# A change to a kernel

A Trainium2 kernel in Tile. Each change is traced through the code before it is run; then its result is given, and at the end why.

## The inputs

From the reference program:

~~~python
D_MODEL = 1024
BATCH = 1
SEQ = 1024
DEPTH = 1
N_META = 16
D_MIX = D_MODEL
D_HYENA = D_MIX // 2
D_HGRN = D_MIX - D_HYENA
HYENA_ORDER = 2
SHORT_CONV = 3
FILTER_EMB = 33
FILTER_BANDS = (FILTER_EMB - 1) // 2
FILTER_HIDDEN = 64
DECAY_TARGET = 1e-2
FAST_DECAY_PCT = 0.3
SLOW_DECAY_PCT = 1.5
HGRN_HEAD_DIM = 128
HGRN_HEADS = D_HGRN // HGRN_HEAD_DIM
CHUNK = 64
N_GROUPS = 8
EXPERTS_PER_GROUP = 8
N_EXPERTS = N_GROUPS * EXPERTS_PER_GROUP
TOP_K = 2
D_EXPERT = D_MODEL // 2
MOE_BLOCK = 128
D_HYENA_PROJ = (HYENA_ORDER + 1) * D_HYENA
D_HGRN_PROJ = 5 * D_HGRN
D_IN_PROJ = D_HYENA_PROJ + D_HGRN_PROJ
EPS = 1e-6
kernel_name = 'hymba_hyena_hgrn2_hmoe_encoder'
_drawn_inputs = setup_inputs
def setup_inputs(seed: int = 0) -> dict:
    key = jax.random.key(seed)
    ks = jax.random.split(key, 25)
    def nrm(k, shape, scale):
        return scale * jax.random.normal(k, shape, jnp.float32)
    return {
        'x': nrm(ks[0], (BATCH, SEQ, D_MODEL), 1.0),
        'meta_tokens': nrm(ks[1], (N_META, D_MODEL), 1.0),
        'w_in': nrm(ks[2], (DEPTH, D_MODEL, D_IN_PROJ), D_MODEL ** -0.5),
        'conv_w': nrm(ks[3], (DEPTH, SHORT_CONV, D_HYENA_PROJ), SHORT_CONV ** -0.5),
        'conv_b': nrm(ks[4], (DEPTH, D_HYENA_PROJ), 0.01),
        'filt_w1': nrm(ks[5], (DEPTH, FILTER_EMB, FILTER_HIDDEN), FILTER_EMB ** -0.5),
        'filt_b1': nrm(ks[6], (DEPTH, FILTER_HIDDEN), 0.1),
        'filt_w2': nrm(ks[7], (DEPTH, FILTER_HIDDEN, FILTER_HIDDEN), FILTER_HIDDEN ** -0.5),
        'filt_b2': nrm(ks[8], (DEPTH, FILTER_HIDDEN), 0.1),
        'filt_w3': nrm(ks[9], (DEPTH, FILTER_HIDDEN, 2 * HYENA_ORDER * D_HYENA), 0.02),
        'filt_freq': 1.0 + nrm(ks[10], (DEPTH, FILTER_HIDDEN), 0.01),
        'filt_skip': nrm(ks[11], (DEPTH, HYENA_ORDER, D_HYENA), 1.0),
        'hyena_norm': 1.0 + nrm(ks[12], (DEPTH, D_HYENA), 0.01),
        'lb_fwd': nrm(ks[13], (DEPTH + 1, D_HGRN), 0.1),
        'lb_bwd': nrm(ks[14], (DEPTH + 1, D_HGRN), 0.1),
        'hgrn_norm': 1.0 + nrm(ks[15], (DEPTH, D_HGRN), 0.01),
        'w_out': nrm(ks[16], (DEPTH, D_MIX, D_MODEL), D_MIX ** -0.5),
        'norm_mix': 1.0 + nrm(ks[17], (DEPTH, D_MODEL), 0.01),
        'norm_ffn': 1.0 + nrm(ks[18], (DEPTH, D_MODEL), 0.01),
        'w_router_group': nrm(ks[19], (DEPTH, D_MODEL, N_GROUPS), D_MODEL ** -0.5),
        'w_router_expert': nrm(ks[20], (DEPTH, D_MODEL, N_GROUPS, EXPERTS_PER_GROUP), D_MODEL ** -0.5),
        'w_gate': nrm(ks[21], (DEPTH, N_EXPERTS, D_MODEL, D_EXPERT), D_MODEL ** -0.5),
        'w_up': nrm(ks[22], (DEPTH, N_EXPERTS, D_MODEL, D_EXPERT), D_MODEL ** -0.5),
        'w_down': nrm(ks[23], (DEPTH, N_EXPERTS, D_EXPERT, D_MODEL), D_EXPERT ** -0.5),
        'norm_final': 1.0 + nrm(ks[24], (D_MODEL,), 0.01),
    }
def setup_inputs(seed=0):
    import zlib
    import numpy as np
    out = dict(_drawn_inputs(seed))
    spreads = {}
    factors = {'filt_freq': 4.538,
     'hyena_norm': 6.187,
     'lb_fwd': 8.0,
     'lb_bwd': 8.0,
     'hgrn_norm': 6.88,
     'norm_mix': 3.395,
     'norm_ffn': 5.099,
     'norm_final': 32.537,
     'conv_b': 2.882}
    for name, (base, spread) in spreads.items():
        noise = np.random.default_rng([zlib.crc32(name.encode()), seed]).standard_normal(out[name].shape)
        drawn = base * np.exp(spread * noise) if base else spread * noise
        out[name] = __import__('jax').numpy.asarray(drawn.astype(out[name].dtype))
    for name, factor in factors.items():
        out[name] = (out[name] * factor).astype(out[name].dtype)
    return out
~~~

## The kernel

This version passes the check below. Parts that the changes do not touch are left out, as marked.

~~~python
import math
import numpy as np
from contextlib import ExitStack
import concourse.bass as bass
import concourse.bacc as bacc
import concourse.tile as tile
from concourse import mybir
from concourse.masks import make_identity
from concourse.bass_utils import run_bass_kernel_spmd
F32 = mybir.dt.float32
F32R = mybir.dt.float32r
BF16 = mybir.dt.bfloat16
# ... lines 13 to 18 left out
DRAM = bass.MemoryType.DRAM
P = 128
SEQ = 1024
META = 16
L = SEQ + META
D = 1024
KT = D // P
DH = 512
NF = 2048
N1 = 8
NR = 128
NE2 = 2 * META - 1
HC = 256
# ... lines 32 to 37 left out
def constants():
# ... lines 39 to 41 left out
    tabm = np.zeros((128, N1, 2, 32), np.float32)
    for n1 in range(N1):
# ... lines 44 to 66 left out
    fold = np.zeros((4, 32, META), np.float32)
    fold[:, :META] = np.eye(META)
    fold = fold.reshape(128, META)
    zt = np.ascontiguousarray(zf.T)
# ... lines 71 to 79 left out
def setup(tc, ctx, I):
    nc = tc.nc
    e = Env()
    e.tc, e.nc, e.I = tc, nc, I
    cst = ctx.enter_context(tc.tile_pool(name="cst", bufs=1))
    e.cst = cst
    e.dr = ctx.enter_context(tc.tile_pool(name="dr", bufs=1, space=DRAM))
    e.ident = cst.tile([P, P], F32, name="ident")
    make_identity(nc, e.ident)
    return e
def rsqrt(e, pool, ss, n):
    nc = e.nc
    p, w = ss.shape
    x = pool.tile([p, w], F32, name="rqx")
    y = pool.tile([p, w], F32, name="rqy")
    t = pool.tile([p, w], F32, name="rqt")
    nc.vector.tensor_scalar(x, ss, 1.0 / n, EPS, op0=ALU.mult, op1=ALU.add)
    yi = y.bitcast(I32)
    nc.vector.tensor_scalar(yi, x.bitcast(I32), 1, None, op0=ALU.logical_shift_right)
    nc.vector.tensor_scalar(yi, yi, -1.0, float(0x5F3759DF), op0=ALU.mult, op1=ALU.add)
    for _ in range(3):
        nc.vector.tensor_mul(t, x, y)
        nc.vector.tensor_mul(t, t, y)
        nc.vector.tensor_scalar(t, t, -0.5, 1.5, op0=ALU.mult, op1=ALU.add)
        nc.vector.tensor_mul(y, y, t)
    return y
def channel_vectors(e, ps):
    nc, I = e.nc, e.I
    rows = e.cst.tile([P, P], F32, name="cvrows")
    nc.vector.memset(rows, 0.0)
    e.cvi = {}
    at = 0
    for name, src in (
        ("conv_w", I["conv_w"][0].rearrange("j (b c) -> (j b) c", c=P)),
        ("conv_b", I["conv_b"][0].rearrange("(b c) -> b c", c=P)),
        ("norm_mix", I["norm_mix"][0].rearrange("(b c) -> b c", c=P)),
        ("lb_fwd", I["lb_fwd"].rearrange("r (b c) -> (r b) c", c=P)),
        ("lb_bwd", I["lb_bwd"].rearrange("r (b c) -> (r b) c", c=P)),
        ("hgrn_norm", I["hgrn_norm"][0].rearrange("(b c) -> b c", c=P)),
        ("hyena_norm", I["hyena_norm"][0].rearrange("(b c) -> b c", c=P)),
        ("norm_ffn", I["norm_ffn"][0].rearrange("(b c) -> b c", c=P)),
    ):
        n = src.shape[0]
        nc.sync.dma_start(rows[at:at + n, :], src)
        e.cvi[name] = at
        at += n
    pt = ps.tile([P, 512], F32, name="t")
    nc.tensor.transpose(pt[:, :P], rows, e.ident)
    e.cv = e.cst.tile([P, P], F32, name="cv")
    nc.vector.tensor_copy(e.cv, pt[:, :P])
# ... lines 130 to 186 stand in the diff
    zt = q.tile([33, L], F32, name="zt")
    nc.sync.dma_start(zt, I["zt"])
    w1 = q.tile([33, 64], F32, name="w1")
    nc.sync.dma_start(w1, I["filt_w1"][0])
    w2 = q.tile([64, 2, 64], F32, name="w2")
    v = q.tile([P, 4], F32, name="v")
    fr, b1, b2 = (I[k][0].rearrange("(c o) -> c o", o=1) for k in ("filt_freq", "filt_b1", "filt_b2"))
    for j in range(2):
        nc.sync.dma_start(w2[:, j, :], I["filt_w2"][0])
        s = slice(64 * j, 64 * j + 64)
# ... lines 197 to 213 stand in the diff
    hend = pool.tile([64, NE2], F32, name="hend")
    nc.vector.tensor_copy(hend, f2[:64, L - NE2:])
    return stk, hend
def filter_ends(e, ps, q, hend):
    nc, I = e.nc, e.I
    w3 = q.tile([64, 2, 2, DH], F32, name="w3e")
    nc.sync.dma_start(w3, I["filt_w3"][0].rearrange("k (d o c) -> k d o c", d=2, o=2))
    wend = q.tile([P, 4, NE2], F32, name="wend")
    nc.sync.dma_start(wend, I["wend"])
    pt = ps.tile([P, 512], F32, name="h")
    pv = pt[:, :16 * NE2].rearrange("p (d o b i) -> p d o b i", d=2, o=2, b=4)
    for d in range(2):
        for o in range(2):
            for b in range(4):
                nc.tensor.matmul(pv[:, d, o, b], w3[:, d, o, b * P:b * P + P], hend, start=True, stop=True)
    F = q.tile([P, 2, 2, 4, NE2], F32, name="fend")
    for d in range(2):
        nc.vector.tensor_mul(F[:, d], pv[:, d], wend[:, None, :, :].to_broadcast([P, 2, 4, NE2]))
    f, b = F[:, 0], F[:, 1]
    m = META - 1
    e.tail = e.hc.tile([P, 2, 4, NE2], F32, name="tail")
    nc.vector.memset(e.tail[:, :, :, :m], 0.0)
    nc.vector.tensor_copy(e.tail[:, :, :, m:m + 1], f[:, :, :, m:m + 1])
    nc.vector.tensor_add(e.tail[:, :, :, m + 1:], f[:, :, :, m + 1:], b[:, :, :, m - 1::-1])
    e.head = e.hc.tile([P, 4, NE2], F32, name="head")
    nc.vector.memset(e.head[:, :, m + 1:], 0.0)
    nc.vector.tensor_copy(e.head[:, :, m:m + 1], b[:, 0, :, m:m + 1])
    nc.vector.tensor_add(e.head[:, :, :m], f[:, 0, :, :m], b[:, 0, :, :m:-1])
# ... lines 242 to 252 left out
def swapped(e, out, U, W, sign, a, b, r=1.0):
# ... lines 254 to 256 left out
    one, two = pair(rows, 2 * U, 2 * W + 1), pair(rows, 2 * W, 2 * U + 1)
    if sign > 0:
        one, two = two, one
# ... lines 260 to 265 left out
def dft8_mid(e, V, W, sign):
    nc = e.nc
    v, w = (t.rearrange("p n z c -> p n (z c)") for t in (V, W))
    nc.vector.tensor_add(w[:, 0:2], v[:, 0:2], v[:, 2:4])
    nc.vector.tensor_sub(w[:, 2:4], v[:, 0:2], v[:, 2:4])
    a, b = V[:, 4:6], V[:, 6:8, ::-1]
    rows = W[:, 4:8].rearrange("p (g n) z c -> p g (n z) c", g=2)
    one, two = rows[:, :, 0:4:3], rows[:, :, 2:0:-1]
    if sign > 0:
        one, two = two, one
    nc.vector.tensor_add(one, a, b)
    nc.vector.tensor_sub(two, a, b)
def dft8_end(e, tmp, W, X, sign):
    nc = e.nc
    w, x = (t.rearrange("p n z c -> p n (z c)") for t in (W, X))
    nc.vector.tensor_add(x[:, 0], w[:, 0], w[:, 1])
    nc.vector.tensor_sub(x[:, 4], w[:, 0], w[:, 1])
# ... lines 283 to 289 stand in the diff
        nc.vector.tensor_add(t[:, :, 1], im, re)
    else:
        nc.vector.tensor_add(t[:, :, 0], re, im)
        nc.vector.tensor_sub(t[:, :, 1], im, re)
    tf = t.rearrange("p n z c -> p n (z c)")
    nc.vector.scalar_tensor_tensor(x[:, 1], tf[:, 0], R2, w[:, 4], op0=ALU.mult, op1=ALU.add)
    nc.vector.scalar_tensor_tensor(x[:, 5], tf[:, 0], -R2, w[:, 4], op0=ALU.mult, op1=ALU.add)
    yield 1
    swapped(e, X, 3, 7, sign, W[:, 5], t[:, 1], R2)
    yield 3
def filters(e, ps, tmp, pool, stk, kdr):
    tc, nc, I = e.tc, e.nc, e.I
    w3v = I["filt_w3"][0].rearrange("k (d o c) -> k d o c", d=2, o=2)
    for o in range(2):
        for h in range(2):
            hs = slice(h * HC, h * HC + HC)
            skip = pool.tile([1, HC], F32, name="skip")
# ... lines 307 to 315 left out
            V = tmp.tile([P, N1, 2, HC], F32, name="V")
            W = tmp.tile([P, N1, 2, HC], F32, name="W")
            for j in (0, 2, 1, 3):
                need = (j, j + 4)
                for n1 in need + tuple((8 - n) % 8 for n in need):
# ... lines 321 to 337 left out
                    fh[n1] = pool.tile([NR, 2, HC], F32R, name="fh", bufs=5)
                    nc.scalar.copy(fh[n1], f)
                    fl[n1] = pool.tile([NR, 2, HC], F32R, name="fl", bufs=5)
                    nc.vector.tensor_sub(fl[n1], f, fh[n1].bitcast(F32))
                A = []
                for n1 in need:
                    n2 = (8 - n1) % 8
                    A.append(ps.tile([P, 512], F32, name="h"))
                    for z in range(2):
                        prods = []
                        for d, n in ((0, n1), (1, n2)):
                            tb = tabs[n][:, :, z * (1 + d), :]
                            prods += [(tb[:, 0], fh[n][:, d]), (tb[:, 0], fl[n][:, d]), (tb[:, 1], fh[n][:, d])]
                        for i, (lhs, rhs) in enumerate(prods):
                            nc.tensor.matmul(A[-1][:, z * HC:z * HC + HC], lhs, rhs,
                                             start=i == 0, stop=i == len(prods) - 1)
# ... lines 354 to 360 stand in the diff
CHUNKS = ((0, 348), (348, 346), (694, 346))
def w_in_block(e, ps, wp, ah, al, blk, dst, func=AF.Copy):
    nc = e.nc
    src = e.I["w_in"][0].rearrange("(k p) c -> p k c", p=P)[:, :, blk * P:blk * P + P]
    whs, wls = [], []
    for j in range(2):
        w = wp.tile([P, KT // 2, P], F32, name="w", bufs=2)
        nc.sync.dma_start(w, src[:, 4 * j:4 * j + 4, :])
        wh = wp.tile([P, KT // 2, P], F32R, name="wh")
        nc.scalar.copy(wh, w)
        wl = wp.tile([P, KT // 2, P], F32R, name="wl")
        nc.vector.tensor_sub(wl, w, wh.bitcast(F32))
        whs.append(wh)
        wls.append(wl)
    for (c0, n) in CHUNKS:
        pt = ps.tile([P, 512], F32, name="w")
# ... lines 377 to 397 left out
        pt = ps.tile([P, 512], F32, name="t")
# ... lines 399 to 407 left out
class Stream:
    def __init__(self, loads, bufs):
        self.loads, self.at = iter(loads), []
        for _ in range(bufs):
            self.done()
    def get(self):
        return self.at.pop(0)
    def done(self):
        load = next(self.loads, None)
        if load:
            self.at.append(load())
# ... lines 419 to 421 left out
    t = hp.tile([P, 2, META, META], F32, name="p1", bufs=1)
# ... lines 423 to 426 left out
def edge_rows(e, ps, hp, u, c):
# ... lines 428 to 431 left out
    pt = ps.tile([P, 512], F32, name="t")
    for b in range(2):
        nc.tensor.transpose(pt[:96, b * P:b * P + P], x[:, b].rearrange("p g i m -> p (g i m)"), e.ident)
    S = hp.tile([96, HC], F32R, name="S", bufs=1)
# ... lines 436 to 438 left out
def long_conv_half(e, ps, pe, tmp, hp, o, h, kdr, udr, ydr, U):
    nc, I = e.nc, e.I
    V = tmp.tile([P, N1, 2, HC], F32, name="V")
    W = tmp.tile([P, N1, 2, HC], F32, name="W")
    S = U["edge"]
    for j in (0, 2, 1, 3):
        A = []
        tabs = e.tb.get()
        for n1 in (j, j + 4):
            tb = tabs[:, n1 // 4].rearrange("p (h z) k -> p h z k", z=2)
            A.append(ps.tile([P, 512], F32, name="h"))
            u = U[n1]
            for z in range(2):
                prods = ((tb[:, 0, z], u[:, 0]), (tb[:, 0, z], u[:, 1]), (tb[:, 1, z], u[:, 0]), (tb[:96, 2, z], S))
                for i, (lhs, rhs) in enumerate(prods):
                    nc.tensor.matmul(A[-1][:, z * HC:z * HC + HC], lhs, rhs, start=i == 0, stop=i == 3)
        e.tb.done()
        fwd_pair(e, tmp, A, j, V)
# ... lines 457 to 463 stand in the diff
    for j in (0, 2, 1, 3):
# ... lines 465 to 476 stand in the diff
        yield
    dft8_mid(e, W, V, 1)
    yield
# ... lines 480 to 492 stand in the diff
            py = ps.tile([P, 512], F32, name="h")
            prods = [(tb[:, 2 * hl + q], zz[:, q]) for q in range(2) for hl, zz in ((0, zh), (0, zl), (1, zh))]
            prods.append((tb[:64, 4], S[:64]))
            for i, (lhs, rhs) in enumerate(prods):
                nc.tensor.matmul(py[:, :HC], lhs, rhs, start=i == 0, stop=i == 6)
            y = hp.tile([NR, HC], F32, name="y")
            nc.vector.tensor_mul(y, py[:, :HC], g.rearrange("p b c -> p (b c)"))
# ... lines 500 to 509 stand in the diff
        yield
    U.clear()
    U.update(new)
    if o == 0:
        hb = slice(2 * h, 2 * h + 2)
        pms = hp.tile([P, HC], F32, name="y")
        nc.scalar.copy(pms, pm[:, :HC])
        pu = pe.tile([P, 512], F32, name="t")
        for b in range(2):
            nc.tensor.matmul(pu[:, b * META:b * META + META], pms[:, b * P:b * P + P], e.fold, start=True, stop=True)
        u = edge_sum(e, hp, e.ends[:, hb, 1], e.head[:, hb])
        nc.vector.tensor_add(u, u, pu[:, :2 * META].rearrange("p (b m) -> p b m", b=2))
        um = hp.tile([P, 2, META], F32, name="um")
# ... lines 523 to 529 stand in the diff
def hyena_streams(e, hp, kdr, udr):
    nc, I = e.nc, e.I
# ... lines 532 to 538 stand in the diff
    def kernel(o, h, j):
        t = hp.tile([P, 2, 2, HC], F32, name="k")
        nc.sync.dma_start(t, kdr[o, h, j])
        return t
    def rows(s, h, n1):
        t = hp.tile([NR, 2, P], F32, name="g", bufs=3)
        nc.sync.dma_start(t, udr[s, 2 * h:2 * h + 2, n1].rearrange("b p c -> p b c"))
        return t
    def each(f, args):
        return [lambda a=a: f(*a) for a in args]
# ... lines 549 to 557 stand in the diff
    hyena_streams(e, hp, kdr, udr)
    for h in range(2):
        U = {}
        for n1 in (0, 4, 2, 6, 1, 5, 3, 7):
            U[n1] = split(e, hp, e.g.get().rearrange("p b c -> p (b c)"))
            e.g.done()
        hb = slice(2 * h, 2 * h + 2)
        u = e.ends[:, hb, 0]
        U["edge"] = edge_rows(e, pe, hp, u, edge_sum(e, hp, u, e.tail[:, 0, hb]))
        for o in range(2):
            yield from long_conv_half(e, ps, pe, tmp, hp, o, h, kdr, udr, ydr, U)
# ... lines 569 to 628 left out
def hgrn_dir(e, gp, t, d):
# ... lines 630 to 634 left out
    if d == 0:
        nc.vector.tensor_tensor_scan(c, e.step, lf, 0.0, op0=ALU.mult, op1=ALU.add)
        o, mid, last, blocks = META, 16, 31, (0, 1, 2, 3)
    else:
        nc.vector.tensor_tensor_scan(c[:, ::-1], e.step[:, META:], lf[:, ::-1], 0.0, op0=ALU.mult, op1=ALU.add)
        o, mid, last, blocks = 0, 15, 0, (3, 2, 1, 0)
    b = c[:, o:].rearrange("p (j a i) -> p j a i", a=4, i=32)
    r, T = b[:, :, :, mid], b[:, :, :, last]
# ... lines 643 to 646 left out
    before = T[:, :, blocks[0]]
# ... lines 648 to 651 left out
        before = now
# ... lines 653 to 665 left out
    if d == 0:
        km = gp.tile([P, META], F32, name="km")
        nc.scalar.activation(km, c[:, :META], AF.Exp, bias=c[:, META - 1:META], scale=-1.0)
# ... lines 669 to 671 left out
    q1, ek, k1 = lf[:, :SEQ], c[:, o:], k[:, o:]
    nc.vector.tensor_sub(q1.rearrange("p (n i) -> p n i", i=32), b32, b32[:, :, mid:mid + 1].to_broadcast([P, 32, 32]))
    nc.scalar.activation(ek, q1, AF.Exp, scale=-1.0)
# ... lines 675 to 679 left out
    for i, (n, x, js) in enumerate((("qn", q1, near), ("qf", q1, far_q), ("kf", k1, far_k))):
        res[n] = gp.tile([P, 8, 2, 32], F32, name=n + name)
        nc.vector.tensor_mul(res[n], x[:, :, js, :], ex[:, :, 8 + 2 * i:10 + 2 * i, None].to_broadcast([P, 8, 2, 32]))
    res.update(q1=q1, k1=k1, ku=ku)
# ... lines 684 to 690 stand in the diff
            c0 = META + (4 * g + i) * P
            nc.tensor.transpose(pt[:, i * P:i * P + P], t["v"][:, c0:c0 + P], e.ident)
        nc.scalar.copy(vt[:, 4 * g:4 * g + 4, :].rearrange("p n c -> p (n c)"), pt)
    pm = ps.tile([P, 512], F32, name="t")
    nc.tensor.transpose(pm[:META, 0:P], f["km"], e.ident)
    nc.tensor.transpose(pm[:META, P:2 * P], t["v"][:, 0:META], e.ident)
    mm = gp.tile([META, 2, P], F32, name="mm")
# ... lines 698 to 704 stand in the diff
        if name == "f":
            pu = ps.tile([P, 512], F32, name="t")
            nc.tensor.matmul(pu[:, :P], mm[:, 0], mm[:, 1], start=True, stop=True)
            nc.scalar.copy(st[:, 0], pu[:, :P])
        for g in (order[:4], order[4:7]):
            pt = ps.tile([P, 512], F32, name="t")
            for i, j in enumerate(g):
                nc.tensor.transpose(pt[:, i * P:i * P + P], kuf[:, j], e.ident)
            kt = gp.tile([P, 4, P], F32, name="kt", bufs=2)
            nc.scalar.copy(kt.rearrange("p n c -> p (n c)")[:, :len(g) * P], pt[:, :len(g) * P])
            pu = ps.tile([P, 512], F32, name="t")
            for i, j in enumerate(g):
                nc.tensor.matmul(pu[:, i * P:i * P + P], kt[:, i], vt[:, j], start=True, stop=True)
            for i, j in enumerate(g):
                nj = j + 1 if name == "f" else j - 1
                if name == "b" and j == 7:
                    nc.scalar.copy(st[:, nj], pu[:, i * P:i * P + P])
# ... lines 722 to 725 left out
def hgrn_out(e, ps, gp, t, f, b, S, vt, h, gy):
    nc = e.nc
    oo = gp.tile([P, SEQ], F32, name="oo")
    ss = gp.tile([P, 8], F32, name="ss")
    for g in range(2):
        pf = ps.tile([P, 512], F32, name="f")
        pb = ps.tile([P, 512], F32, name="b")
        for i in range(4):
# ... lines 734 to 745 left out
            for dst, a, m, lhs, c0, rhs in jobs:
                nc.tensor.matmul(dst[32 * a:32 * a + m, c0:c0 + m], lhs, rhs, start=True, stop=True,
                                 tile_position=(0, 32 * a))
        pr = gp.tile([P, 4, P], F32, name="pr")
        p2 = gp.tile([P, 4, 32], F32, name="p2")
        for dst, src, m in ((pr, pf, e.mf), (p2, pb[:, :P], e.mb)):
# ... lines 752 to 761 left out
        for i in range(4):
            j, c = 4 * g + i, i * P
            prods = [(vt[:, j], pr[:, i]), (S["f"][:, j], f["q1"][:, j].rearrange("p a i -> p (a i)"))]
            if j < 7:
                prods.append((S["b"][:, j], b["q1"][:, j].rearrange("p a i -> p (a i)")))
            for n, (lhs, rhs) in enumerate(prods):
                nc.tensor.matmul(po[:, c:c + P], lhs, rhs, start=n == 0, stop=n == len(prods) - 1)
        nc.scalar.copy(oo[:, 512 * g:512 * g + 512], po)
        sq = gp.tile([P, 512], F32, name="sq")
        nc.scalar.activation(sq, po, AF.Square)
# ... lines 772 to 774 left out
        nc.vector.tensor_copy(ss[:, 4 * g:4 * g + 4], pn[:, 0:4])
    r = rsqrt(e, gp, ss, P)
    for g in range(2):
        pr = ps.tile([P, 512], F32, name="b")
        for i in range(4):
# ... lines 780 to 794 stand in the diff
    ys = []
    for n1 in range(N1):
        y = pool.tile([NR, DH], F32, name="hy", bufs=N1)
        nc.sync.dma_start(y, ydr[n1])
        junk = pool.tile([NR, DH], F32, name="hj")
        nc.scalar.activation(junk, y, AF.Square, accum_out=ss[:, n1:n1 + 1])
        ys.append(y)
    r = rsqrt(e, pool, ss, DH)
    for n1 in range(N1):
        nc.vector.tensor_scalar(ys[n1], ys[n1], r[:, n1:n1 + 1], None, op0=ALU.mult)
    for cb in range(4):
        g = col(e, "hyena_norm", cb)
        for n0 in (0, 4):
# ... lines 808 to 811 left out
            src = pt[:, :n * NR].rearrange("p (n r) -> p n r", r=NR)
# ... lines 813 to 820 left out
        w = pool.tile([P, 512], F32, name="wo")
# ... lines 822 to 825 left out
def w_out_tile(e, ps, yh, yl, c0, w, tt, res, half):
    nc = e.nc
    wh, wl = w
    n = wh.shape[1]
    ts = slice(c0 + tt * P, c0 + tt * P + P)
    cs = slice(512 * half, 512 * half + 512)
    pt = ps.tile([P, 512], F32, name="wo")
    for i in range(n):
        for j, (lhs, rhs) in enumerate(((yh, wh), (yh, wl), (yl, wh))):
            nc.tensor.matmul(pt, lhs[:, i, ts], rhs[:, i, :], start=i + j == 0, stop=i == n - 1 and j == 2)
    nc.vector.tensor_add(res[:, cs], pt, res[:, cs])
def w_out_hyena(e, ps, pool, yh, yl, hres):
    for half in range(2):
        w = w_out_load(e, pool, range(4), half, "")
# ... lines 840 to 852 stand in the diff
    return yh, yl
NE = 64
SLOTS = 64
FAR = 4096.0
def router_constants(e, rp, c):
    nc, I = e.nc, e.I
    c.gain = rp.tile([P, D], F32, name="gain", bufs=1)
    nc.sync.dma_start(c.gain, I["norm_ffn"].to_broadcast([P, D]))
    c.wr = rp.tile([P, KT, 72], F32, name="wr", bufs=1)
    nc.sync.dma_start(c.wr[:, :, 0:8], I["w_router_group"][0].rearrange("(k p) g -> p k g", p=P))
    nc.sync.dma_start(c.wr[:, :, 8:72], I["w_router_expert"][0].rearrange("(k p) g x -> p k (g x)", p=P))
    for k in range(KT):
        nc.vector.tensor_scalar(c.wr[:, k], c.wr[:, k], col(e, "norm_ffn", k), None, op0=ALU.mult)
# ... lines 866 to 882 left out
def router_group(e, ps, rp, c, hres, tiles, hndr):
# ... lines 884 to 887 left out
    for i, tt in enumerate(tiles):
        res = hres[:, tt]
        junk = rp.tile([P, D], BF16, name="junk", bufs=1)
        nc.scalar.activation(junk, res, AF.Square, accum_out=ss[:, i:i + 1])
        xt = rp.tile([P, KT, P], F32, name="hnt")
# ... lines 893 to 922 left out
def choose(e, rp, c, ts):
# ... lines 924 to 945 left out
    p2 = rp.tile([P, n], F32, name="p2")
# ... lines 947 to 960 left out
def route(e, ps, rp, kp, c):
# ... lines 962 to 972 left out
    pt = ps.tile([P, 512], F32, name="l")
# ... lines 974 to 982 left out
    tab.src = kp.tile([P, NE], I32, name="src")
    tab.dst = kp.tile([P, NE], I32, name="dst")
    tab.gate = kp.tile([P, NE], F32, name="gates")
    two = rp.tile([P, NE], I32, name="two", bufs=1)
    nc.vector.tensor_scalar(tab.dst, pt[:, :NE], 2.0, c.half2, op0=ALU.mult, op1=ALU.add)
    nc.vector.tensor_scalar(two, tab.dst, 2, 1, op0=ALU.arith_shift_right, op1=ALU.logical_shift_left)
    nc.vector.tensor_scalar(tab.src, tab.dst, 1, None, op0=ALU.bitwise_and)
    nc.vector.tensor_tensor(tab.src, tab.src, two, op=ALU.bitwise_or)
# ... lines 991 to 1003 left out
def expert_weights(e, pools, i):
    nc, I = e.nc, e.I
# ... lines 1006 to 1012 left out
    if i >= AHEAD:
        e.tc.add_manual_dep(d.ins, e.wdma[i - AHEAD].name,
                            mybir.DependencyInfo(mybir.DependencyClass.Sync, mybir.DependencyReason.DATA), reason="queue depth")
    return w
def expert(e, ps, xp, W, src, dst, gate, hnv, ydv, clear):
# ... lines 1018 to 1025 left out
    pt = ps.tile([P, 4, 2, SLOTS], F32, name="xt")
    for j in range(4):
        nc.tensor.transpose(pt[:, j].rearrange("p h s -> p (h s)"), xg[:, j::4], e.ident)
    xt = xp.tile([P, 4, 2, SLOTS], F32, name="xt")
# ... lines 1030 to 1044 left out
    py = ps.tile([P, 512], F32, name="y")
# ... lines 1046 to 1049 left out
    nc.vector.tensor_scalar(y, py, gate, None, op0=ALU.mult)
# ... lines 1051 to 1053 left out
def overflow(e, ps, op, tab, hnv, ydv):
    tc, nc, I = e.tc, e.nc, e.I
    over = nc.values_load(tab.over[0:1, 0:1], min_val=0, max_val=SEQ)
    with tc.If(over > SLOTS):
# ... lines 1058 to 1115 left out
        with tc.For_i(0, n, 1) as i:
# ... lines 1117 to 1119 left out
            W = []
            for j, name in enumerate(("w_gate", "w_up", "w_down")):
                w = op.tile([P, 2, 4, 512], F32, name=f"ow{j}")
                src = I[name][0, bass.ds(x, 1)].rearrange("e a b -> (e a) b")
# ... lines 1124 to 1135 left out
def final(e, fp, hres, yd, out):
    nc, I = e.nc, e.I
    gain = fp.tile([P, D], F32, name="fg", bufs=1)
    nc.sync.dma_start(gain, I["norm_final"].rearrange("(o d) -> o d", o=1).to_broadcast([P, D]))
    for g in range(4):
        ss = fp.tile([P, 2], F32, name="fs")
        ys = []
        for i in range(2):
# ... lines 1144 to 1148 left out
            junk = fp.tile([P, D], BF16, name="fj")
# ... lines 1150 to 1156 left out
def weave(main, side, ratio):
    due = 0.0
    for i, _ in enumerate(main):
        while due <= i + 1:
            next(side, None)
            due += ratio
    for _ in side:
        pass
class Banks:
    def __init__(self, pool, bufs):
        self.pool, self.bufs = pool, bufs
    def tile(self, shape, dtype, name):
        return self.pool.tile(shape, dtype, name=name, bufs=self.bufs[name])
def build(tc, I, out):
    nc = tc.nc
    with ExitStack() as ctx:
        e = setup(tc, ctx, I)
        kdr = e.dr.tile([2, 2, 4, P, 2, 2, HC], F32, name="kdr")
# ... lines 1175 to 1180 stand in the diff
            p = tc.tile_pool(name="ps", bufs=1, space=PSUM, side=side, reuse_waits="tile")
            return Banks(stack.enter_context(p), bufs)
        def pool(stack, name, bufs=1, side="left"):
            return stack.enter_context(tc.tile_pool(name=name, bufs=bufs, side=side, reuse_waits="tile"))
        cr = ctx.enter_context(ExitStack())
# ... lines 1186 to 1192 stand in the diff
            al = ap.tile([P, KT, L], F32R, name="al")
            wp = pool(cr, "wp", 3, side="right")
# ... lines 1195 to 1211 stand in the diff
                pass
            for _ in hgrn_in(e, ps, wp, cp, ah, al, pdr):
                pass
        c2 = ctx.enter_context(ExitStack())
        gp = pool(c2, "gp")
        psg = psum(c2, t=2, f=1, b=1)
        hgrn_constants(e, gp)
        T = [hgrn_first(e, gp, pdr, 0)]
        cr.close()
# ... lines 1221 to 1230 stand in the diff
            hy = pool(c4, "hy", side="right")
            yh = hy.tile([P, 4, SEQ], F32R, name="yhh")
            yl = hy.tile([P, 4, SEQ], F32R, name="yhl")
            with ExitStack() as c5:
                hyena_out(e, ps, pool(c5, "ho", side="right"), ydr, yh, yl)
            fill = w_out_hyena(e, ps, pool(c4, "wo", 2, side="right"), yh, yl, hres)
            for tt in range(8):
# ... lines 1238 to 1250 stand in the diff
                w_out_tile(e, ps, yh, yl, 0, w, tt, hres[:, tt], half)
# ... lines 1252 to 1258 stand in the diff
        c6 = ctx.enter_context(ExitStack())
        we = [pool(c6, "we", 6)]
        e.wdma = []
        W = [expert_weights(e, we, i) for i in range(6)]
        with ExitStack() as c2:
            ps = psum(c2, t=2, l=2, wo=2)
            c = Env()
            rq = pool(c2, "rq", 2)
            route_tiles(rq, kp, c)
            route_constants(e, rq, c)
            with ExitStack() as c4:
                rp = pool(c4, "rp", 2, side="right")
# ... lines 1271 to 1282 left out
        with ExitStack() as c2:
            ps = psum(c2, xt=2, gu=2, ht=2, y=2)
            xp = pool(c2, "xp", 2)
# ... lines 1286 to 1299 left out
def kernel(**inputs):
    nc = bacc.Bacc("TRN2", target_bir_lowering=False, num_devices=1)
    arrays, I = {}, {}
    feeds = {n: np.ascontiguousarray(inputs[n]) for n in _INS}
    feeds.update(constants())
    for n, a in feeds.items():
        arrays[f"in_{n}"] = a
        I[n] = nc.dram_tensor(f"in_{n}", a.shape, mybir.dt.from_np(a.dtype), kind="ExternalInput").ap()
# ... lines 1308 to 1312 left out
~~~

## The check

Each version is built for the chip and then run in the instruction-level simulator with its race detector on. The run must end, and the outputs must be finite and agree with the reference within bounds. A version can fail by a data race, a semaphore race, a deadlock, NaN or inf, wrong values, a read of memory that it has not written, or a refusal by the build. The simulator fills memory that was never written with NaN and refuses most reads of bytes that still belong to an earlier tile. Tile gives a tile its slot at its first write; tiles of one tag take their slots in the order in which the code first writes them, while other ready work may be reordered; a deadlock over slots is found when the kernel is built.

## Change 1, to the kernel above

~~~diff
--- before.py
+++ after.py
@@ -130,57 +130,66 @@
 def col(e, name, i):
     j = e.cvi[name] + i
     return e.cv[:, j:j + 1]
-def phase_a(e, ps, ah, al):
-    tc, nc, I = e.tc, e.nc, e.I
-    with tc.tile_pool(name="xa", bufs=4) as xp, tc.tile_pool(name="xs", bufs=2) as xs:
-        def norm(srcs, n):
-            xs_ = []
-            s = xs.tile([n, len(srcs)], F32, name=f"s{n}")
-            for i, src in enumerate(srcs):
-                x = xp.tile([n, D], F32, name="x")
-                nc.sync.dma_start(x, src)
-                junk = xs.tile([n, D], F32, name="junk", bufs=1)
-                nc.scalar.activation(junk, x, AF.Square, accum_out=s[:, i:i + 1])
-                xs_.append(x)
-            r = rsqrt(e, xs, s, D)
-            for i, x in enumerate(xs_):
-                nc.vector.tensor_scalar(x, x, r[:, i:i + 1], None, op0=ALU.mult)
-            return xs_
-        def put(pt, kt, sl):
-            g = col(e, "norm_mix", kt)
-            nc.scalar.activation(ah[:, kt, sl], pt, AF.Copy, scale=g)
-            nc.vector.scalar_tensor_tensor(al[:, kt, sl], pt, g, ah[:, kt, sl].bitcast(F32),
-                                           op0=ALU.mult, op1=ALU.subtract)
-        m, = norm([I["meta_tokens"]], META)
-        pt = ps.tile([P, 512], F32, name="w")
+def load_x(e, xp):
+    nc, I = e.nc, e.I
+    m = xp.tile([META, D], F32, name="xm")
+    def tile(i):
+        x = xp.tile([P, D], F32, name="x", bufs=6)
+        nc.sync.dma_start(x, I["x"][0, i * P:i * P + P, :])
+        return x
+    first = [tile(i) for i in range(4)]
+    nc.sync.dma_start(m, I["meta_tokens"])
+    return m, tile, first
+def phase_a(e, ps, xp, m, tile, xs, ah, al):
+    nc = e.nc
+    def norm(tiles):
+        n = tiles[0].shape[0]
+        s = xp.tile([n, len(tiles)], F32, name=f"s{n}", bufs=2)
+        for i, x in enumerate(tiles):
+            junk = xp.tile([P, D], BF16, name="junk", bufs=2)
+            nc.scalar.activation(junk[:n], x, AF.Square, accum_out=s[:, i:i + 1])
+        r = rsqrt(e, xp, s, D)
+        for i, x in enumerate(tiles):
+            nc.vector.tensor_scalar(x, x, r[:, i:i + 1], None, op0=ALU.mult)
+    def put(pt, kt, sl):
+        g = col(e, "norm_mix", kt)
+        nc.scalar.activation(ah[:, kt, sl], pt, AF.Copy, scale=g)
+        return nc.vector.scalar_tensor_tensor(al[:, kt, sl], pt, g, ah[:, kt, sl].bitcast(F32),
+                                              op0=ALU.mult, op1=ALU.subtract)
+    for g in range(4):
+        two = xs[2 * g:2 * g + 2]
+        if g < 2:
+            xs += [tile(4 + 2 * g), tile(5 + 2 * g)]
+        norm(two)
         for kt in range(KT):
-            nc.tensor.transpose(pt[:, kt * 16:kt * 16 + 16], m[:, kt * P:kt * P + P], e.ident[:META, :META])
-        for kt in range(KT):
-            put(pt[:, kt * 16:kt * 16 + 16], kt, slice(0, META))
-        for g in range(2):
-            xt = norm([I["x"][0, (4 * g + i) * P:(4 * g + i + 1) * P, :] for i in range(4)], P)
+            if kt % 2 == 0:
+                pt = ps.tile([P, 512], F32, name="w")
+            c = 256 * (kt % 2)
+            for i in range(2):
+                nc.tensor.transpose(pt[:, c + i * P:c + i * P + P], two[i][:, kt * P:kt * P + P], e.ident)
+            last = put(pt[:, c:c + 256], kt, slice(META + g * 256, META + g * 256 + 256))
+        if g == 0:
+            norm([m])
+            pt = ps.tile([P, 512], F32, name="w")
             for kt in range(KT):
-                pt = ps.tile([P, 512], F32, name="w")
-                for i in range(4):
-                    nc.tensor.transpose(pt[:, i * P:i * P + P], xt[i][:, kt * P:kt * P + P], e.ident)
-                put(pt, kt, slice(META + g * 512, META + g * 512 + 512))
-def sine(e, pool, out, arg, n):
-    nc = e.nc
-    w = arg.shape[1]
-    k = pool.tile([n, w], F32, name="sink")
-    r = pool.tile([n, w], F32, name="sinr")
+                nc.tensor.transpose(pt[:, kt * 16:kt * 16 + 16], m[:, kt * P:kt * P + P], e.ident[:META, :META])
+            for kt in range(KT):
+                put(pt[:, kt * 16:kt * 16 + 16], kt, slice(0, META))
+    return last
+def sine(e, pool, r):
+    nc = e.nc
+    k = pool.tile([P, r.shape[1]], F32, name="sink", bufs=1)[:r.shape[0]]
     magic = 12582912.0
     c1 = 6.28125
     c2 = float(np.float32(round((2 * math.pi - c1) * 2 ** 21) / 2 ** 21))
     c3 = float(np.float32(2 * math.pi - c1 - c2))
-    nc.vector.tensor_scalar(k, arg, 1.0 / (2 * math.pi), magic, op0=ALU.mult, op1=ALU.add)
+    nc.vector.tensor_scalar(k, r, 1.0 / (2 * math.pi), magic, op0=ALU.mult, op1=ALU.add)
     nc.vector.tensor_scalar(k, k, -magic, None, op0=ALU.add)
-    nc.vector.scalar_tensor_tensor(r, k, -c1, arg, op0=ALU.mult, op1=ALU.add)
-    nc.vector.scalar_tensor_tensor(r, k, -c2, r, op0=ALU.mult, op1=ALU.add)
-    nc.vector.scalar_tensor_tensor(r, k, -c3, r, op0=ALU.mult, op1=ALU.add)
+    for c in (c1, c2, c3):
+        nc.vector.scalar_tensor_tensor(r, k, -c, r, op0=ALU.mult, op1=ALU.add)
     lim = float(np.nextafter(np.float32(math.pi), np.float32(0)))
     nc.vector.tensor_scalar(r, r, lim, -lim, op0=ALU.min, op1=ALU.max)
-    nc.scalar.activation(out, r, AF.Sin)
+    nc.scalar.activation(r, r, AF.Sin)
 def filter_hidden(e, ps, pool, q):
     tc, nc, I = e.tc, e.nc, e.I
     stk = pool.tile([P, N1, NR], F32R, name="stk", bufs=1)
@@ -197,17 +206,17 @@
         nc.sync.dma_start(v[s, 0:1], fr)
         nc.sync.dma_start(v[s, 1:2], b1)
         nc.sync.dma_start(v[s, 2:3], b2)
-    arg = q.tile([P, L], F32, name="arg")
     h1 = q.tile([64, L], F32, name="h1")
     f2 = q.tile([P, L], F32, name="f2")
     CH = L // 4
-    for (lhs, rhs, n, b) in ((w1, zt, 64, 1), (w2.rearrange("k j c -> k (j c)"), h1, P, 2)):
+    for (lhs, rhs, out, b) in ((w1, zt, h1, 1), (w2.rearrange("k j c -> k (j c)"), h1, f2, 2)):
+        n = out.shape[0]
         for c in range(4):
             pt = ps.tile([P, 512], F32, name="h")
             nc.tensor.matmul(pt[:n, :CH], lhs, rhs[:, c * CH:(c + 1) * CH], start=True, stop=True)
-            nc.vector.tensor_scalar(arg[:n, c * CH:(c + 1) * CH], pt[:n, :CH], v[:n, b:b + 1], v[:n, 0:1],
+            nc.vector.tensor_scalar(out[:, c * CH:(c + 1) * CH], pt[:n, :CH], v[:n, b:b + 1], v[:n, 0:1],
                                     op0=ALU.add, op1=ALU.mult)
-        sine(e, q, h1 if n == 64 else f2, arg[:n, :], n)
+        sine(e, q, out)
     f2v = f2[:, :SEQ].rearrange("p (r n) -> p n r", n=N1)
     nc.scalar.copy(stk, f2v)
     nc.vector.tensor_sub(stk[64:], f2v[64:], stk[64:].bitcast(F32))
@@ -283,7 +292,7 @@
     yield 0
     swapped(e, X, 2, 6, sign, W[:, 2], W[:, 3])
     yield 2
-    t = tmp.tile([P, 2, 2, HC], F32, name="bt")
+    t = tmp.tile([P, 2, 2, HC], F32, name="p1", bufs=1)
     re, im = W[:, 6:8, 0], W[:, 6:8, 1]
     if sign > 0:
         nc.vector.tensor_sub(t[:, :, 0], re, im)
@@ -354,7 +363,7 @@
                 fwd_pair(e, tmp, A, j, V)
                 yield
             dft8_mid(e, V, W, -1)
-            for j in dft8_end(e, tmp, W, V, -1):
+            for j in dft8_end(e, pool, W, V, -1):
                 nc.sync.dma_start(kdr[o, h, j], V[:, j::4])
                 if j % 2:
                     yield
@@ -457,7 +466,7 @@
         yield
     dft8_mid(e, V, W, -1)
     yield
-    for _ in dft8_end(e, tmp, W, V, -1):
+    for _ in dft8_end(e, hp, W, V, -1):
         pass
     yield
     w = W.rearrange("p n z c -> p n (z c)")
@@ -465,12 +474,11 @@
         kt = e.k.get()
         x = V[:, j::4]
         p1 = hp.tile([P, 2, 2, HC], F32, name="p1", bufs=1)
-        p2 = hp.tile([P, 2, 2, HC], F32, name="p2", bufs=1)
         nc.vector.tensor_mul(p1, x, kt)
-        nc.vector.tensor_mul(p2, x, kt[:, :, ::-1])
+        nc.vector.tensor_mul(x, x, kt[:, :, ::-1])
         e.k.done()
+        nc.vector.tensor_add(x[:, :, 1], x[:, :, 0], x[:, :, 1])
         nc.vector.tensor_sub(x[:, :, 0], p1[:, :, 0], p1[:, :, 1])
-        nc.vector.tensor_add(x[:, :, 1], p2[:, :, 0], p2[:, :, 1])
         v = V.rearrange("p n z c -> p n (z c)")
         nc.vector.tensor_add(w[:, j], v[:, j], v[:, 4 + j])
         nc.vector.tensor_sub(w[:, 4 + j], v[:, j], v[:, 4 + j])
@@ -480,13 +488,18 @@
     new = {}
     if o == 0:
         pm = pe.tile([P, 512], F32, name="t")
-    for j in dft8_end(e, tmp, V, W, 1):
+    for j in dft8_end(e, hp, V, W, 1):
         tabs = e.ti.get()
         for n1 in (j, j + 4):
             z = W[:, n1]
             zh = hp.tile([P, 2, HC], F32R, name="zh")
             nc.scalar.copy(zh, z)
-            zl = hp.tile([P, 2, HC], F32R, name="zl")
+            if o == 0:
+                for q in range(2):
+                    r0 = 64 * (n1 // 4) + 32 * q
+                    nc.tensor.matmul(pm[r0:r0 + 32, :HC], e.tabm[:, n1, q], z[:, q], start=j == 0, stop=j == 3,
+                                     tile_position=(0, r0))
+            zl = hp.tile([P, 2, HC], F32R, name="zl", bufs=1)
             nc.vector.tensor_sub(zl, z, zh.bitcast(F32))
             tb = tabs[:, n1 // 4]
             g = e.g.get()
@@ -500,10 +513,6 @@
             e.g.done()
             if o == 0:
                 new[n1] = split(e, hp, y)
-                for q in range(2):
-                    r0 = 64 * (n1 // 4) + 32 * q
-                    nc.tensor.matmul(pm[r0:r0 + 32, :HC], e.tabm[:, n1, q], z[:, q], start=j == 0, stop=j == 3,
-                                     tile_position=(0, r0))
             else:
                 nc.sync.dma_start(ydr[n1, :, h * HC:h * HC + HC], y)
         e.ti.done()
@@ -523,7 +532,7 @@
         nc.vector.tensor_mul(um, u, e.ends[:, 4 + 2 * h:6 + 2 * h, 0])
         U["edge"] = edge_rows(e, pe, hp, um, edge_sum(e, hp, um, e.tail[:, 1, hb]))
 def split(e, hp, y):
-    u = hp.tile([NR, 2, HC], F32R, name="u", bufs=9)
+    u = hp.tile([NR, 2, HC], F32R, name="u", bufs=8)
     e.nc.scalar.copy(u[:, 0], y)
     e.nc.vector.tensor_sub(u[:, 1], y, u[:, 0].bitcast(F32))
     return u
@@ -532,7 +541,7 @@
     pairs = (0, 2, 1, 3)
     def table(src, shape, name):
         def load(j):
-            t = hp.tile(shape, F32R, name=name)
+            t = hp.tile(shape, F32R, name=name, bufs=3)
             nc.gpsimd.dma_start(t.rearrange("p n h k -> p n (h k)"), src[j::4].rearrange("n p k -> p n k"))
             return t
         return load
@@ -549,9 +558,9 @@
     steps = [(o, h, j) for h in range(2) for o in range(2) for j in pairs]
     fwd = table(I["tabf"].rearrange("n p h z k -> n p (h z k)"), [NR, 2, 6, 128], "tb")
     inv = table(I["tabi"].rearrange("n p h r -> n p (h r)"), [P, 2, 5, NR], "ti")
-    e.tb = Stream(each(fwd, [(j,) for o, h, j in steps]), 2)
+    e.tb = Stream(each(fwd, [(j,) for o, h, j in steps]), 3)
     e.k = Stream(each(kernel, steps), 2)
-    e.ti = Stream(each(inv, [(j,) for o, h, j in steps]), 2)
+    e.ti = Stream(each(inv, [(j,) for o, h, j in steps]), 3)
     e.g = Stream(each(rows, [(s, h, n1) for h in range(2) for s in range(3) for j in pairs for n1 in (j, j + 4)]), 3)
 def hyena(e, ps, pe, tmp, hp, kdr, udr, ydr):
     nc = e.nc
@@ -684,7 +693,7 @@
     return res
 def hgrn_states(e, ps, gp, t, f, b):
     nc = e.nc
-    vt = gp.tile([P, 8, P], F32, name="vt")
+    vt = gp.tile([P, 8, P], F32, name="vt", bufs=2)
     for g in range(2):
         pt = ps.tile([P, 512], F32, name="t")
         for i in range(4):
@@ -698,7 +707,7 @@
     nc.scalar.copy(mm.rearrange("p a c -> p (a c)"), pm[:META, :2 * P])
     S = {}
     for name, r, order in (("f", f, range(8)), ("b", b, range(7, -1, -1))):
-        st = gp.tile([P, 8, P], F32, name="st" + name)
+        st = gp.tile([P, 8, P], F32, name="st" + name, bufs=2)
         S[name] = st
         kuf = r["ku"].rearrange("p j a i -> p j (a i)")
         order = list(order)
@@ -780,15 +789,18 @@
             nc.tensor.matmul(pr[:, i * P:i * P + P], r[:, 4 * g + i:4 * g + i + 1].to_broadcast([P, P]), e.ident,
                              start=True, stop=True)
         ts = slice(512 * g, 512 * g + 512)
-        y = gy[h][:, ts]
-        nc.vector.scalar_tensor_tensor(y, oo[:, ts], col(e, "hgrn_norm", h), pr, op0=ALU.mult, op1=ALU.mult)
-        nc.vector.tensor_mul(y, y, t["g"][:, ts])
+        y = oo[:, ts]
+        nc.vector.scalar_tensor_tensor(y, y, col(e, "hgrn_norm", h), pr, op0=ALU.mult, op1=ALU.mult)
+        nc.vector.tensor_mul(gy[:, ts], y, t["g"][:, ts])
 def hgrn_first(e, gp, pdr, h):
     t = hgrn_load(e, gp, pdr, h)
     return t, hgrn_dir(e, gp, t, 0), hgrn_dir(e, gp, t, 1)
-def hgrn_second(e, ps, gp, h, T, gy):
+def hgrn_second(e, ps, gp, h, T, gdr, gy):
     S, vt = hgrn_states(e, ps, gp, *T)
-    hgrn_out(e, ps, gp, *T, S, vt, h, gy)
+    y = gy if h == 3 else T[0]["g"]
+    hgrn_out(e, ps, gp, *T, S, vt, h, y)
+    if h < 3:
+        e.nc.sync.dma_start(gdr[h], y)
 def hyena_out(e, ps, pool, ydr, yh, yl):
     nc = e.nc
     ss = pool.tile([NR, N1], F32, name="hss", bufs=1)
@@ -840,13 +852,13 @@
         for tt in range(8):
             w_out_tile(e, ps, yh, yl, 0, w, tt, hres[:, tt], half)
             yield
-def hgrn_split(e, pool, gy, heads):
-    nc = e.nc
-    n = heads.stop - heads.start
+def hgrn_split(e, pool, ys):
+    nc = e.nc
+    n = len(ys)
     yh = pool.tile([P, n, SEQ], F32R, name=f"ygh{n}")
     yl = pool.tile([P, n, SEQ], F32R, name=f"ygl{n}")
-    for i in range(n):
-        y = gy[heads.start + i]
+    for i, load in enumerate(ys):
+        y = load()
         for ts in (slice(0, 512), slice(512, 1024)):
             nc.scalar.copy(yh[:, i, ts], y[:, ts])
             nc.vector.tensor_sub(yl[:, i, ts], y[:, ts], yh[:, i, ts].bitcast(F32))
@@ -1175,6 +1187,7 @@
         udr = e.dr.tile([3, 4, N1, NR, P], F32, name="udr")
         ydr = e.dr.tile([N1, NR, DH], F32, name="ydr")
         pdr = e.dr.tile([20, P, L], F32, name="pdr")
+        gdr = e.dr.tile([3, P, SEQ], F32, name="gdr")
         hndr = e.dr.tile([SEQ, D], F32, name="hndr")
         yd = e.dr.tile([SEQ, 2, D], F32, name="yd")
         def psum(stack, side="left", **bufs):
@@ -1186,7 +1199,6 @@
         with ExitStack() as c1:
             psh = psum(c1, h=4)
             ps = psum(cr, side="right", w=3, t=1)
-            channel_vectors(e, ps)
             e.hc = pool(cr, "hc", side="right")
             ap = pool(cr, "at", side="right")
             ah = ap.tile([P, KT, L], F32R, name="ah")
@@ -1195,17 +1207,21 @@
             cp = pool(cr, "cp", 2, side="right")
             e.ends = cp.tile([P, 12, 2, META], F32, name="ends", bufs=1)
             e.tabm = e.hc.tile([P, N1, 2, 32], F32, name="tabm")
-            nc.sync.dma_start(e.tabm, I["tabm"])
             e.fold = e.hc.tile([P, META], F32, name="fold")
-            nc.sync.dma_start(e.fold, I["fold"])
             tmp = pool(c1, "tmp")
             with ExitStack() as c2:
                 sp = pool(c2, "sp")
                 with ExitStack() as c4:
+                    xp = pool(c4, "xa")
+                    x = load_x(e, xp)
+                    channel_vectors(e, ps)
+                    last = phase_a(e, ps, xp, *x, ah, al)
                     mlp = pool(c4, "mlp")
-                    stk, hend = filter_hidden(e, psh, sp, mlp)
-                    filter_ends(e, psh, mlp, hend)
-                    phase_a(e, ps, ah, al)
+                    with tc.issue_after(last.ins):
+                        stk, hend = filter_hidden(e, psh, sp, mlp)
+                        filter_ends(e, psh, mlp, hend)
+                    nc.sync.dma_start(e.tabm, I["tabm"])
+                    nc.sync.dma_start(e.fold, I["fold"])
                 weave(filters(e, psh, tmp, pool(c2, "fp", 2), stk, kdr), conv(e, ps, wp, cp, pool(c2, "up", side="right"), ah, al, udr), 24 / 12)
             hpool = pool(c1, "hp", 2)
             for _ in hyena(e, psh, ps, tmp, hpool, kdr, udr, ydr):
@@ -1221,10 +1237,7 @@
         hp = pool(ctx, "hres", side="right")
         hres = hp.tile([P, 8, D], F32, name="hres")
         c3 = ctx.enter_context(ExitStack())
-        gy = [pool(c3, "gy3", side="right").tile([P, SEQ], F32, name="gy3")]
-        cy = ctx.enter_context(ExitStack())
-        gp3 = pool(cy, "gy", side="right")
-        gy = [gp3.tile([P, SEQ], F32, name=f"gy{i}") for i in range(3)] + gy
+        gy = pool(c3, "gy", side="right").tile([P, SEQ], F32, name="gy")
         c7 = ctx.enter_context(ExitStack())
         ps = psum(c7, side="right", t=2, wo=2)
         with ExitStack() as c4:
@@ -1238,13 +1251,18 @@
                 nc.sync.dma_start(hres[:, tt], I["x"][0, tt * P:tt * P + P, :])
             for h in range(3):
                 T.append(hgrn_first(e, gp, pdr, h + 1))
-                hgrn_second(e, psg, gp, h, T[h], gy)
+                hgrn_second(e, psg, gp, h, T[h], gdr, gy)
                 for _ in range(6):
                     next(fill, None)
+        cy = ctx.enter_context(ExitStack())
         gs = pool(cy, "gs", side="right")
         wo = pool(cy, "wo2", 2, side="right")
-        hgrn_second(e, psg, gp, 3, T[3], gy)
-        yh, yl = hgrn_split(e, gs, gy, range(0, 3))
+        hgrn_second(e, psg, gp, 3, T[3], gdr, gy)
+        def head(h):
+            y = wo.tile([P, SEQ], F32, name="gyl")
+            nc.sync.dma_start(y, gdr[h])
+            return y
+        yh, yl = hgrn_split(e, gs, [lambda h=h: head(h) for h in range(3)])
         for half in range(2):
             w = w_out_load(e, wo, range(4, 7), half, "b")
             for tt in range(8):
@@ -1252,7 +1270,7 @@
         cy.close()
         gc = pool(c3, "gc", side="right")
         last = [w_out_load(e, gc, (7,), half, f"l{half}") for half in range(2)]
-        yh, yl = hgrn_split(e, gc, gy, range(3, 4))
+        yh, yl = hgrn_split(e, gc, [lambda: gy])
         c7.close()
         c2.close()
         kp = pool(ctx, "kp")
~~~

### Trace

1. Inventory of the diff.
- `load_x` and the new `phase_a`: pool "xa", tags x (6 bufs), xm, junk (BF16, 2), s128/s16, rq*; PSUM tag w.
- `sine`, `filter_hidden`: in place on `h1`/`f2`; tags arg and sinr go.
- `dft8_end`: scratch tag "p1", one slot, from `pool` or `hp`.
- `long_conv_half`: p2 goes, product in place; `pm` matmuls move up; zl has one slot.
- `split`: u 9 to 8. Tables tb, ti: 3 slots, Streams 3 deep.
- `hgrn_states`: vt, stf, stb get two slots.
- `hgrn_out`, `hgrn_second`, `hgrn_split`: heads 0-2 pass through DRAM `gdr`, head 3 through `gy`.
- `build`: order of setup, `issue_after`, pool stacks.

2. `load_x`. The call `phase_a(e, ps, xp, *x, ah, al)` unpacks m, tile, xs, in the order of the parameters. Trips: g=0 takes x0,x1 and loads x4,x5 (slots 5 and 6). g=1 takes x2,x3 and loads x6,x7, which need the slots of x0,x1. Their last readers are the g=0 transposes, written before. g=2 takes xs[4:6], g=3 takes xs[6:8], and no more loads occur. Every row block 0..7 is used once, at columns META+256g; g=3 ends at 16+1024=1040=L.

3. PSUM in `phase_a`. For even kt a new w tile; c is 0 or 256, so two kt share a bank of 512 fp32. Could the kt=1 transposes meet the reads of kt=0 in that bank? Both touch one tile in one bank, and Tile's bank-level tracking orders any two engines on it. The transposes accumulate nothing, so a cleared bit at kt=1 costs no data at columns 0..255. The meta tokens get their own w tile, 8*16=128 columns. There are three w slots, each read by its `put` before reuse.

4. `norm`. `junk[:n]` is BF16, but the sum goes through `accum_out=s`, fp32; the Trainium skill's page on activation tables has the accumulator add fp32 results. The form already stands in `router_group`. For m, n=16, s16 is [16,1], and rsqrt's single-slot tiles are read by the scalings before the next rsqrt rewrites them. All s columns are written before the read.

5. `channel_vectors` now follows `load_x` but precedes `phase_a`, so `e.cv` is written before `col(e, "norm_mix", kt)`. `e.ident` comes from setup. `e.tabm` and `e.fold` are loaded after the filters' setup; their readers are in `long_conv_half`, later still.

6. `issue_after(last.ins)`. `last` is the g=3, kt=7 result of `scalar_tensor_tensor`, a Vector instruction, since `put` returns it. Does an edge make a cycle? It points from later Vector instructions of `filter_hidden`/`filter_ends` back to `last`. `last` depends on x loads, w banks, `e.cv` and ah/al, none of which waits on the filter code: that code uses h banks and tiles of mlp, sp and `e.hc`. Layer-1 matmuls can fill four h banks early; layer 2 needs h1 anyway. No cycle.

7. `sine` in place. k = round(r/2π) is formed from the unreduced r, then r = k*(-c)+r for c1, c2, c3. The old form read arg in the first and r afterwards: same values. `sink` is [P,1040] sliced to 64 or 128 partitions. For layer 2, rhs is h1 after its Sin and out is f2, with `v[:128, 2:3]`. Chunks of 260 cover 1040.

8. `dft8_end` with "p1". Last read of t is `swapped(e, X, 3, 7, ..., t[:, 1], R2)` before `yield 3`. In the inverse loop the body runs between yields with t alive. Does it ask for another p1? It takes zh, zl, y, g, u, ti; no p1. The edge sum, which has p1, is after the loop, and forward use ends before `p1 = hp.tile(...)` in the product loop. In `filters`, lines 307 to 315 and 321 to 337 are left out; the code after the generator's start only does DMAs and yields. Conv, woven in, has other pools.

9. The complex product. p1 = (xr*kr, xi*ki). Then x = (xr*ki, xi*kr), written over x after p1 read it. x1 = x0+x1 = imaginary part; only afterwards x0 = p1_0-p1_1. The order matters: the add reads x0 before the sub overwrites it, and the add stands first. `e.k.done()` follows both kt reads. Overlaps are exact, output over the same elements, so no shifted in-place hazard.

10. `pm` matmuls. n1=j gives r0 0 and 32, n1=j+4 gives 64 and 96: four quadrants, each started at j=0 and stopped at j=3, order 0,2,1,3. The Trainium skill's PSUM page makes groups in different quadrants independent. Reading `z[:, q]` earlier is safe: `W[:, n1]` is complete at the yield. PE now does these before `py`; `pm` is in tag t, whose next requests, pu and edge_rows, come after `pms` is copied. zl with one slot: its readers are the py products of that trip.

11. u with 8 slots. After 8 splits, all are full. `new[n1]` at o=0 needs the slot of an old u, whose readers are the forward matmuls over j=0,2,1,3, all written earlier in the same call. The inverse loop reads no U[n1], S only. For h=1 the o=1 forward matmuls of h=0 release them. Eight suffice.

12. Streams. tb: three loads at init; get, four-product matmuls, done asks for the fourth into slot 1 after its reads. ti likewise, with `e.ti.done()` after both n1.

13. Space. hp: tb +6144, ti +5120, p2 -4096, zl -2048, u -2048, so +3072; tmp loses bt, 4096. Net -1024. Filters: fp +4096, tmp -4096. During phase_a: x and junk 20480 become x, xm, junk 32768; mlp loses arg and sinr, 8320: about +4 KB. That total cannot be formed from the print. hgrn: gp +12288, gy -12288. In the gs phase gyl adds 8192, but gs's 24576 plus 8192 equals hy's 32768 and w_out holds three rows, not four.
While `cr` is still open at `hgrn_first`, gp is 12288 larger; the sum has left-out parts.

14. `hgrn_second`. y is `T[0]["g"]`, with T the tuple of head h. `tensor_mul(gy[:, ts], y, t["g"][:, ts])` is in place on g, exact overlap, halves disjoint. Could the g tile of head h be lost to head h+1, loaded first? g was already read at this same place for the gating, so it lives until there, and the new DMA is one more reader that holds it. `y = oo[:, ts]` is private, written by the copy from po. The row for `hgrn_load` is left out.

15. `gdr`. Three writes, [P,SEQ] each; `head(h)` reads them back by sync DMA. Queue order would not do, but `gdr` is a DRAM tile and Tile tracks the read after write. gyl has two slots; the third load waits for head 0's copy and sub, already written. `lambda: gy` gives head 3's tile, filled by `hgrn_second(…, 3, …)`.

16. Stacks. cy is now entered after c4 closes, on top of c7, and closes before gc opens and c7 closes. Right-side order is gy, then gs/wo2, then gc: last in, first out.

17. Weighing. No fault is found. The riskiest new access is the in-place product; it is closed by `nc.vector.tensor_add(x[:, :, 1], x[:, :, 0], x[:, :, 1])` standing before the sub. Next is u with 8 slots, closed by the forward loop preceding the splits. What remains is space in totals that cannot be formed. The forecast is a pass.

Verdict before the run: it passes the check (chance of passing: 83 in 100).

### Result

The version passed the check.

## Why change 1 passed

A near version was refused by the build:

~~~text
ValueError: Not enough space for pool "hp" with 79 kb per partition, max_allocated=0 in MemoryType.SB. There was 72.125 kb per partition left
  Pool allocated at kernel.py:1194
  line 1323, in kernel: build(tc, I, out)
  line 1182, in build: with ExitStack() as ctx:
~~~

From that version to this one (the hunks that bear on the fault; 8 others are left out):

~~~diff
--- before.py
+++ after.py
@@ -364,5 +364,5 @@
                 yield
             dft8_mid(e, V, W, -1)
-            for j in dft8_end(e, tmp, W, V, -1):
+            for j in dft8_end(e, pool, W, V, -1):
                 nc.sync.dma_start(kdr[o, h, j], V[:, j::4])
                 if j % 2:
@@ -475,10 +475,9 @@
         x = V[:, j::4]
         p1 = hp.tile([P, 2, 2, HC], F32, name="p1", bufs=1)
-        p2 = hp.tile([P, 2, 2, HC], F32, name="p2", bufs=1)
         nc.vector.tensor_mul(p1, x, kt)
-        nc.vector.tensor_mul(p2, x, kt[:, :, ::-1])
+        nc.vector.tensor_mul(x, x, kt[:, :, ::-1])
         e.k.done()
+        nc.vector.tensor_add(x[:, :, 1], x[:, :, 0], x[:, :, 1])
         nc.vector.tensor_sub(x[:, :, 0], p1[:, :, 0], p1[:, :, 1])
-        nc.vector.tensor_add(x[:, :, 1], p2[:, :, 0], p2[:, :, 1])
         v = V.rearrange("p n z c -> p n (z c)")
         nc.vector.tensor_add(w[:, j], v[:, j], v[:, 4 + j])
@@ -501,5 +500,5 @@
                     nc.tensor.matmul(pm[r0:r0 + 32, :HC], e.tabm[:, n1, q], z[:, q], start=j == 0, stop=j == 3,
                                      tile_position=(0, r0))
-            zl = z.bitcast(F32R)
+            zl = hp.tile([P, 2, HC], F32R, name="zl", bufs=1)
             nc.vector.tensor_sub(zl, z, zh.bitcast(F32))
             tb = tabs[:, n1 // 4]
@@ -534,5 +533,5 @@
         U["edge"] = edge_rows(e, pe, hp, um, edge_sum(e, hp, um, e.tail[:, 1, hb]))
 def split(e, hp, y):
-    u = hp.tile([NR, 2, HC], F32R, name="u", bufs=9)
+    u = hp.tile([NR, 2, HC], F32R, name="u", bufs=8)
     e.nc.scalar.copy(u[:, 0], y)
     e.nc.vector.tensor_sub(u[:, 1], y, u[:, 0].bitcast(F32))
~~~

The place that the message names is pool "hp", opened while "tmp" and the open right-side pools also hold SBUF. The near version asked 79 kb with 72.125 kb left.

Four differences bear on that figure. Dropping `p2` saves 4096 B and `u` going from `bufs=9` to `bufs=8` saves 2048 B. Giving `zl` its own slot, where the near version wrote `z.bitcast(F32R)`, costs 2048 B. So hp needs 75 kb.

`dft8_end(e, pool, W, V, -1)` in `filters` takes the 4096-byte "p1" out of "tmp", so 76.125 kb should be left. That leaves 1.125 kb. The last two figures are arithmetic, not printed. By it each saving is needed: keeping `p2` gives 79 kb, keeping nine `u` gives 77 kb, and keeping "p1" in "tmp" leaves 72.125 kb. The rule, that a pool must fit in what is left, comes from the message.

The savings are also sound in value. `tensor_add(x[:, :, 1], x[:, :, 0], x[:, :, 1])` reads the in-place products before the `tensor_sub` overwrites `x[:, :, 0]`. Each old `u` has had its last forward matmul before `new[n1] = split(e, hp, y)` asks for its slot.

On a chip. No chip run of this version is shown, and a pass in the simulator leaves that open.

The trace in hindsight. The forecast was right. Step 13 decided the tight place: hp +3072, "tmp loses bt, 4096. Net -1024". Recounted: 6144 + 5120 - 4096 - 2048 - 2048 = 3072. Set against the message, the starting kernel had hp at 72 kb with 72.125 kb left, so shrinking by 1 kb gives the 1.125 kb of slack. The trace did not see how thin this was and ranked the in-place product and the eight `u` slots as riskiest; steps 9 and 11 close both correctly. The totals for the phase with "xa" and "mlp" and for `hgrn_first` with `cr` open rested on left-out parts; the result settles that they fit. Step 8 on other users of "p1" and step 14 on `hgrn_load` rested partly on left-out lines.

To carry over. When a change deepens prefetch tags in a nearly full pool, add up the slots of that pool and of every pool open beside it, including which pool a shared scratch tag lands in; then check that each buffer saved has had its last read.
